# A change to a kernel

A Trainium2 kernel in raw Bass. Each change is traced through the code before it is run; then its result is given, and at the end why.

## The inputs

From the reference program:

~~~python
D_MODEL = 1024
BATCH = 1
SEQ = 512
DEPTH = 2
N_HEADS = 16
HEAD_DIM = D_MODEL // N_HEADS
N_KV_HEADS = 4
GROUP = N_HEADS // N_KV_HEADS
ROT_DIM = HEAD_DIM // 4
ROPE_THETA = 500000.0
WINDOW = 128
BLOCK = 128
CONV_WIDTH = D_MODEL
CONV_K = 3
D_FF = -(-8 * D_MODEL // (3 * 256)) * 256
Q_W = N_HEADS * HEAD_DIM
KV_W = N_KV_HEADS * HEAD_DIM
IN_COLS = Q_W + 2 * KV_W + 3 * CONV_WIDTH + 2 * D_MODEL
RMS_EPS = 1e-6
NEG_INF = -1e30
DEPTH_2 = 1
HEAD_DIM_2 = 64
N_MIXERS = 4
N_HEADS_TOTAL = D_MODEL // HEAD_DIM_2
HPM = N_HEADS_TOTAL // N_MIXERS
GW = HPM * HEAD_DIM_2
MIX_WIDTH = GW * N_MIXERS
DIFF_QK_DIM = HEAD_DIM_2 // 2
D_FF_2 = 2816
CONV_WIDTH_2 = 3
NUM_BUCKETS = 32
MAX_EXACT = NUM_BUCKETS // 2
MAX_DISTANCE = 128
N_BIAS_HEADS = 2 * HPM
Q_BLOCK = 128
CMP_LEN = 32
CMP_STRIDE = 16
SEL_LEN = 64
N_SEL = 16
WINDOW_2 = 512
FORCED_SCORE = 1.0e4
NEG = -1.0e30
EPS = 1e-6
P_IN = sum(SPLIT_SIZES)
_drawn_inputs = setup_inputs
def setup_inputs(seed=0):
    out = dict(first_inputs(seed))
    for name, value in second_inputs(seed + 1).items():
        if name != "x":
            out[name + "_2"] = value
    return out
def setup_inputs(seed=0):
    import zlib
    import numpy as np
    out = dict(_drawn_inputs(seed))
    spreads = {}
    factors = {'attn_sink': 8.0,
     'rel_bias_2': 4.963,
     'ada_b_2': 5.37,
     'norm_mix_g_2': 8.0,
     'norm_ffn_g_2': 8.0,
     'diff_qnorm_g_2': 8.0,
     'diff_knorm_g_2': 8.0,
     'diff_lambda_2': 29.287,
     'diff_subln_g_2': 51.162,
     'fox_qnorm_g_2': 8.0,
     'fox_knorm_g_2': 8.0,
     'fox_b_f_2': 47.147,
     'nsa_qnorm_g_2': 8.0,
     'nsa_knorm_g_2': 8.0,
     'nsa_pe_2': 3.017,
     'ffn_conv_b_2': 24.115}
    for name, (base, spread) in spreads.items():
        noise = np.random.default_rng([zlib.crc32(name.encode()), seed]).standard_normal(out[name].shape)
        drawn = base * np.exp(spread * noise) if base else spread * noise
        out[name] = __import__('jax').numpy.asarray(drawn.astype(out[name].dtype))
    for name, factor in factors.items():
        out[name] = (out[name] * factor).astype(out[name].dtype)
    return out
~~~

## The kernel

This version passes the check below. Parts that the changes do not touch are left out, as marked.

~~~python
from contextlib import ExitStack
import concourse.bass as bass
from concourse import mybir
F32 = mybir.dt.float32
F32R = mybir.dt.float32r
ALU = mybir.AluOpType
ACT = mybir.ActivationFunctionType
AX = mybir.AxisListType
P = 128
S = 512
D = 1024
KT = D // P
# ... lines 13 to 63 left out
        elif name[0] == "down" and name[3] == 2 and name[2] < ADA_DOWN:
            out.append(("ada", 24 * name[1] + KT + ADA_UP + name[2]))
    return out
PROJ = [("z", 8), ("z", 10), ("v2", 4), ("z", 9), ("z", 11), ("fg",), ("z", 4), ("z", 6), ("v2", 5), ("v2", 2), ("z", 5),
# ... lines 68 to 73 stand in the diff
TILE.update({("mixedb", o): TILE["mixed", o] for o in range(KT)})
PART = {"mixed": (0, 6), "mixedb": (6, KT)}
Q_TILE = {"diff": 0, "fox": 4, "stick": 8, "slc": 12, "win": 12}
PAIR = {"diff": 0, "fox": 2, "stick": 4, "slc": 6, "win": 6}
def k_tile(kind, j):
    return {"diff": 2 + j, "fox": 6 + j, "stick": 10 + j, "slc": 14, "win": 15}[kind]
# ... lines 80 to 84 left out
N = {name: i for i, name in enumerate(GEMM)}
# ... lines 86 to 94 left out
    at = 0
# ... lines 96 to 111 left out
    at = 0
# ... lines 113 to 116 left out
N_CONST = _ccols([("ident", P), ("mean", P), ("bo64", P), ("qmask", 2), ("qmask4", 4), ("kvmask", 2),
                  ("onehot", 4), ("rowvalid", 4)])
AUX1 = {"cos": 0, "sin": S, "band": 2 * S, "rot": 2 * S + 384}
AUX2 = {"flip": 0, "bo32": P, "sneg": 2 * P, "s01": 3 * P}
# ... lines 121 to 123 left out
BAND_W = [256, 384, 384, 256]
BAND_OFF = [0, 256, 640, 1024]
BAND_START = [0, 0, 128, 256]
# ... lines 127 to 135 left out
VALUES = [("turn", 0), ("turn", 1), ("pv", 0), ("turn", 2), ("pv", 1), ("turn", 3), ("pv", 2), ("pv", 3)]
GROUP = ("group",)
def band_order():
    def scores(p, q):
        return [("scores", p, q)] + ([("sink", p)] if q == QT - 1 else []) if p < KT else []
    g, out = [GROUP], []
    for q in range(QT):
        out += scores(0, q) + g * 2
    out += g * 3 + [("den", 0)]
    for p in range(KT):
        out += g * 7 + [("turn", p, 0)] + g * 2 + [("turn", p, 1)] + g + [("pv", p, 0)] + scores(p + 1, 0) + g * 2
        out += [("turn", p, 2)] + g + [("pv", p, 1)] + scores(p + 1, 1) + g * 2
        out += [("turn", p, 3)] + g + [("pv", p, 2)] + scores(p + 1, 2) + g * 2
        out += [("pv", p, 3), ("keep", p)] + scores(p + 1, 3)
# ... lines 150 to 153 left out
def second_order():
    beside = {24 + 6 * j + 4: [("vector", j)] for j in range(4)}
    beside.update({50: [("forget",)], 53: [("gates",)], 62: [("factor", 0)], 64: [("factor", 1)]})
    out, at = [], [24]
    def groups(n):
        for _ in range(n):
            out.append(GROUP)
# ... lines 161 to 175 stand in the diff
        if UNITS[u][0] == "diff":
            out.append(("oround", u))
    groups(3)
    for q in range(QT):
# ... lines 180 to 197 stand in the diff
    def __init__(self):
        self.sems, self.count, self.points = {}, {}, {}
    def up(self, sem, *names, by=1):
        self.count[sem] = self.count.get(sem, 0) + by
        for name in names:
            assert self.points.get(name, (sem, self.count[sem])) == (sem, self.count[sem]), name
            self.points[name] = sem, self.count[sem]
        return self.sems.get(sem), by
    def at(self, *name):
        if not self.sems:
            return None, 1
        sem, value = self.points[name]
        return self.sems[sem], value
# ... lines 211 to 220 left out
class Mem:
    def __init__(self, nc, ctx):
        lo = (nc.sbuf_base + 63) // 64 * 64
        self.end = lo
        def sb(name, shape, dt=F32, offset=None):
# ... lines 226 to 239 left out
        self.KK = sb("KT", [P, 2, S])
# ... lines 241 to 243 left out
        self.MH = sb("MH", [P, KT, S], F32R, offset=r0 + 4 * K16)
        self.ML = sb("ML", [P, KT, S], F32R, offset=r0 + 5 * K16)
# ... lines 246 to 264 left out
            t = sb(name, shape, dt, offset=h["at"])
# ... lines 266 to 293 left out
        self.acc, self.sb, self.ptb, self.ob, self.misc = ps[0:3], ps[2:4], ps[4:6], ps[6], ps[7]
# ... lines 295 to 298 left out
        self.bo32, self.bo64 = self.AUX[:, AUX2["bo32"]:AUX2["bo32"] + P], self.const("bo64", P)
# ... lines 300 to 303 left out
        self.turned = [[self.PT[:, 0:384], self.PT[:, 384:768]], [self.PT[:, 768:1152], self.PB[:, 0:384]]]
        self.both = [self.SCR[:, 2 * CAUSAL_OFF[q]:2 * CAUSAL_OFF[q] + 2 * CAUSAL_W[q]] for q in range(QT)]
        self.causal = [[self.both[q][:, a * CAUSAL_W[q]:(a + 1) * CAUSAL_W[q]] for q in range(QT)] for a in range(2)]
        self.second = [[self.SOFT[:, 896 * a + 384 * (q % 2):896 * a + 384 * (q % 2) + CAUSAL_W[q]] for q in range(QT)]
                       for a in range(2)]
# ... lines 309 to 331 left out
    def z(self, z):
        return self.Z2[:, z if z < 4 else z + 4 if z < 8 else z - 4 if z < 12 else z - 8, :]
    def v2(self, i):
        return self.V2[:, {2: 0, 3: 1, 4: 2, 5: 3, 0: 4, 1: 5, 6: 6}[i], :, :]
    def strip(self, kind, j, a, w):
        if kind == "diff":
            return self.STRIP[:, 2 * j + a, 0:w][:, ::-1]
        if kind == "fox":
            return self.STRIP[:, 4, 0:w][:, ::-1]
        return self.WINN[:, 2 * j + a, WN - S:WN - S + w][:, ::-1]
def tensor_program(e, m, c):
# ... lines 343 to 347 left out
    def later(*runs):
        state["late"] += runs
# ... lines 350 to 352 left out
    def chunk(name, hi_x, lo_x, k0=0, nk=KT, ready=None, ks=None):
        n, b, several = N[name], BANK[name], name[0] in ("down", "down2", "phi")
        first, tile = not several or name[-1] == 0, name[:-1] if several else name
        last = not several or name[-1] == (N_PHI - 1 if name[0] == "phi" else 2)
        s, r, bank = n % SPLIT, PLACE[name] % RING, m.acc[b][:, :]
        ks = list(range(nk)) if ks is None else ks
        for k in ks:
            if k in LATE_AT:
                late()
            if k == ks[0]:
                e.wait_ge(*c.at("lo", n))
                if first:
                    if state["acc"][b] is not None:
                        e.wait_ge(*c.at("acc_free", *state["acc"][b]))
                    state["acc"][b] = tile
            if ready is not None:
                ready(k)
            hi, lo = m.WH[:, s, k, :], m.WL[:, r, k, :]
            if name[0] == "phi":
                e.matmul(bank[:, 0:P], hi, m.KPHL[:, k0 + k, :], start=first and k == 0, stop=False)
                mm = e.matmul(bank[:, 0:64], lo, hi_x[:, k0 + k, :], start=False, stop=last and k == nk - 1)
            else:
                e.matmul(bank, hi, hi_x[:, k0 + k, :], start=first and k == ks[0], stop=False)
                e.matmul(bank, hi, lo_x[:, k0 + k, :], start=False, stop=False)
                mm = e.matmul(bank, lo, hi_x[:, k0 + k, :], start=False, stop=last and k == ks[-1])
            if k == ks[-1]:
                mm.then_inc(*c.up("chunk_done", ("done", n)))
            yield
    def whole(steps):
        for _ in steps:
            pass
# ... lines 384 to 390 left out
    def three_chunks(one, two, three, v=None):
# ... lines 392 to 414 left out
    def qkv(l):
        ready = h_ready("mix", l)
# ... lines 417 to 425 left out
    def modulate(idx):
        take_misc("mod", idx)
        e.wait_ge(*c.at("ada_sum", idx))
        e.matmul(m.misc[:, 0:1], m.MP[:, :], m.ONEB[:, :], start=True, stop=True).then_inc(*c.up("mod_mm", ("mod_mm", idx)))
    def convolution(l):
        for pair in range(KT):
# ... lines 432 to 434 left out
    def take_scores(bank, *use):
        if state["sb"][bank] is not None:
            e.wait_ge(*c.at("sb_free", *state["sb"][bank]))
        state["sb"][bank] = use
    def band(l, what, pair, q=0):
        t, hp = pair % 2, (l, pair)
        half = [slice(0, 64), slice(64, P)]
        if what == "scores":
            w, k0 = BAND_W[q], BAND_START[q]
            e.wait_ge(*c.at("roped", "q", l, pair))
            for a in range(2):
                take_scores(a, hp, q, a)
            for a in range(2):
                e.matmul(m.sb[a][:, 0:w], m.ZQ[half[a], pair, P * q:P * q + P], m.KK[half[a], t, k0:k0 + w],
                         start=True, stop=True).then_inc(*c.up("scored", ("scored", hp, q, a)))
        elif what == "turn":
            k = q
            blocks = [x for x in range(QT) if abs(x - k) <= 1]
            for a in range(2):
                e.wait_ge(*c.at("pn", hp, a, max(blocks)))
# ... lines 455 to 461 left out
                tr.then_inc(*c.up("turned", ("turned", hp, k, a)))
        elif what == "pv":
# ... lines 464 to 469 left out
            for a in range(2):
                mm = e.matmul(m.ob[half[a], BAND_START[k]:BAND_START[k] + w], m.V1[:, t, k, half[a]],
                              m.turned[k % 2][a][:, 0:w], start=k == 0, stop=k == QT - 1, skip_group_check=True)
            mm.then_inc(*c.up("valued", ("pv", hp, k)))
    def convolution_and_band(l):
        gemm = convolution(l)
        for what, *which in CONV_ORDER:
            if what == "group":
                next(gemm)
# ... lines 479 to 482 left out
    def gates(l):
        for j in range(KT):
            whole(chunk(("ga", l, j), m.HH, m.HL))
            if j:
                later(lambda: None, lambda j=j: modulate(l * 24 + j - 1))
# ... lines 488 to 492 left out
    def mean_of_out(r):
        take_misc("om", r)
        e.wait_ge(*c.at("sq_sum", r))
        e.matmul(m.misc[:, :], m.const("mean", P), m.SQA, start=True, stop=False)
# ... lines 497 to 507 stand in the diff
        three_chunks(*(chunk(name, m.HH, m.HL, ready=ready) for name in (("gate", l, 0), ("up", l, 0), ("gate", l, 1))),
                     2 * l + 1)
        whole(chunk(("up", l, 1), m.HH, m.HL))
        for j in range(2, FT):
            whole(chunk(("gate", l, j), m.HH, m.HL))
            if j % 2 == 0 and j <= 2 * ADA_UP:
                later(lambda: None, lambda j=j: modulate(l * 24 + KT + j // 2 - 1))
            whole(chunk(("up", l, j), m.HH, m.HL))
    def down(l):
        for o in range(KT):
            whole(chunk(("down", l, o, 0), m.FH, m.FL,
                        ready=(lambda k: e.wait_ge(*c.at("f", l, k))) if o == 0 else None))
            whole(chunk(("down", l, o, 1), m.FH, m.FL, k0=KT,
                        ready=(lambda k: e.wait_ge(*c.at("f", l, KT + k))) if o == 0 else None))
            if o < ADA_DOWN:
                later(lambda: None, lambda o=o: modulate(l * 24 + KT + ADA_UP + o))
            whole(chunk(("down", l, o, 2), m.FH, m.FL, k0=2 * KT, nk=FT - 2 * KT,
                        ready=(lambda k: e.wait_ge(*c.at("f", l, 2 * KT + k))) if o == 0 else None))
# ... lines 526 to 534 left out
    def normed(z, mat):
        take_misc("zn", z)
        e.wait_ge(*c.at("z_sq", z))
        e.matmul(m.misc[:, :], mat, m.sq2[NORMED.index(z) % 2], start=True, stop=True).then_inc(*c.up("mean_done", ("zn", z)))
    def turn_v2(i):
        take_misc("v2", i)
        e.wait_ge(*c.at("v2_raw", i))
        for q in range(QT):
            tr = e.transpose(m.misc[:, P * q:P * q + P], m.V2RAW[:, P * q:P * q + P], m.ident)
        tr.then_inc(*c.up("v_turned", ("v2_turned", i)))
# ... lines 545 to 551 stand in the diff
        for name in PROJ[3:]:
            yield from chunk(name, m.HH, m.HL)
            after_projection(name)
        for name in BESIDE:
            if name[0] == "mixed":
                yield from chunk(name, m.O2H, m.O2L, nk=6, ready=mixed_ready if name[1] == 0 else None)
# ... lines 558 to 577 left out
    def decay_factor(i):
        take_misc("factor", i)
        e.wait_ge(*c.at("decay_scan"))
        e.wait_ge(*c.at("selected"))
# ... lines 582 to 605 stand in the diff
                    *c.up("scored", ("scored", u, q, a, 0)))
    def turn(u, k):
        for a in range(2):
            e.wait_ge(*c.at("pn", u, QT - 1, a))
# ... lines 610 to 612 left out
            for x in range(k, QT):
                tr = e.transpose(m.ptb[a][:, P * (x - k):P * (x - k) + P], m.causal[a][x][:, P * k:P * k + P], m.ident)
            tr.then_inc(*c.up("turned", ("turned", u, k, a)))
    def outputs(kind, j):
        return m.acc[NSA_BANK] if PAIR[kind] == 6 and j else m.ob
    def pv(u, k):
        kind, j = UNITS[u]
        bank = outputs(kind, j)
        first = k == 0 and kind != "win"
        if first and bank is m.ob:
            e.wait_ge(*c.at("o_free", *state["o"]))
            state["o"] = "h", PAIR[kind] + j
        elif first:
# ... lines 626 to 633 left out
        for a in range(2):
            mm = e.matmul(bank[half[a], P * k:S], m.v2(i)[:, k, half[int(kind == "win") if nsa else a]],
                          m.turned2[k % 2][a][:, 0:S - P * k], start=first, stop=k == QT - 1 and not nsa,
                          skip_group_check=True)
        mm.then_inc(*c.up("valued", ("pv", u, k)))
    def compressed(what, j):
        if what == "cscores":
            for a in range(2):
                take_scores(a, "c", j, a)
            for a in range(2):
                for q in range(QT):
                    mm = e.matmul(m.sb[a][:, 32 * q:32 * q + 32], m.z(12 + j)[half[a], P * q:P * q + P], m.KC[half[a], 0:32],
                                  start=True, stop=True, skip_group_check=True)
                mm.then_inc(*c.up("scored", ("scored", "c", j, a)))
        elif what == "cturn":
            e.wait_ge(*c.at("cnormal", j))
            for a in range(2):
# ... lines 651 to 655 left out
                tr.then_inc(*c.up("turned", ("turned", "c", j, a)))
        elif what == "cvalue":
# ... lines 658 to 660 left out
            for a in range(2):
                mm = e.matmul(bank[half[a], :], m.VC[:, :], m.turnedc[a][0:32, :], start=False, stop=True,
                              skip_group_check=True)
            mm.then_inc(*c.up("valued", ("pv", "c", j)))
    def compression(step):
        if step == 1:
            take_misc("kcn")
            e.wait_ge(*c.at("kc_sq"))
            e.matmul(m.misc[:, 0:32], m.bo64, m.sq2[0][:, 0:32], start=True, stop=True).then_inc(*c.up("mean_done", ("kcn",)))
# ... lines 670 to 672 left out
    def normed_o(u):
        take_misc("on", u)
        e.wait_ge(*c.at("o_sq", u))
        e.matmul(m.misc[:, :], m.bo64, m.O2HF[:, PAIR["diff"] + UNITS[u][1], :], start=True, stop=True).then_inc(
# ... lines 677 to 702 left out
        elif what in ("cscores", "cturn", "cvalue"):
# ... lines 704 to 713 left out
    for o in range(KT):
        whole(chunk(("down2", o, 0), m.FH, m.FL, ready=(lambda k: e.wait_ge(*c.at("f", 2, k))) if o == 0 else None))
        whole(chunk(("down2", o, 1), m.FH, m.FL, k0=KT,
                    ready=(lambda k: e.wait_ge(*c.at("f", 2, KT + k))) if o == 0 else None))
        whole(chunk(("down2", o, 2), m.FH, m.FL, k0=2 * KT, nk=FT - 2 * KT,
                    ready=(lambda k: e.wait_ge(*c.at("f", 2, 2 * KT + k))) if o == 0 else None))
def scalar_program(e, m, c):
    state = {"late": []}
    def later(*runs):
        state["late"] += runs
# ... lines 724 to 736 left out
    def chunk(name, done=None, nk=KT, split_at=0):
        for k in range(nk):
            if k == split_at:
                split_hi(N[name] + AHEAD)
            if k in LATE_AT:
                late()
            if k == nk - 1 and done is not None:
                e.wait_ge(*c.at("done", N[name]))
                done()
            yield
    def whole(steps):
        for _ in steps:
            pass
# ... lines 750 to 754 left out
    def rstd(out, use, n=S, free_after=True):
        e.wait_ge(*c.at(*use))
        e.activation(out, m.misc[:, 0:n], ACT.Ln, bias=m.EPSB[:, :]).then_inc(*c.up("norm", ("misc_free", *use)))
        e.wait_ge(*c.at("misc_free", *use))
        return e.activation(out, out, ACT.Exp, scale=-0.5)
# ... lines 760 to 764 left out
    def qkv(l):
# ... lines 766 to 771 left out
        first = N["k", l, 0]
# ... lines 773 to 782 left out
        for pair in range(KT):
# ... lines 784 to 787 left out
    def band(l, what, pair, q=0):
        hp = l, pair
        col = lambda group, a, q=0, n=1: m.ST[:, 8 * group + 4 * a + q:8 * group + 4 * a + q + n]
        if what == "scores":
            for a in range(2):
                dst = m.band[a][q]
                e.wait_ge(*c.at("minimum", hp, q, a))
                e.activation(dst, dst, ACT.Exp, bias=col(0, a, q), scale=-1.0, accum_out=col(1, a, q)).then_inc(
                    *c.up("exponent", ("p", hp, q, a)))
        elif what == "sink":
            for a in range(2):
                e.activation(col(2, a, 0, QT), col(0, a, 0, QT), ACT.Exp, bias=m.small("sink", l * 16 + 2 * pair + a)).then_inc(
                    *c.up("exponent", *([("sink", hp)] if a else [])))
        elif what == "turn":
            k, w = q, BAND_W[q]
            for a in range(2):
                before = (l, pair, k - 2) if k >= 2 else (l, pair - 1, k + 2) if pair else (l - 1, KT - 1, k + 2)
                if before[0] >= 0:
                    e.wait_ge(*c.at("pv", before[:2], before[2]))
                e.wait_ge(*c.at("turned", hp, k, a))
                e.activation(m.turned[k % 2][a][:, 0:w], m.ptb[a][:, 0:w], ACT.Copy).then_inc(
                    *c.up("pt_even", ("pt", hp, k, a)))
        elif what == "keep":
            e.wait_ge(*c.at("pv", hp, QT - 1))
# ... lines 812 to 821 left out
    def sigmoid(l, j, slot):
        dst = m.CV[:, slot * S:slot * S + S]
        e.wait_ge(*c.at("gate_in", l, j, slot))
        e.activation(dst, dst, ACT.Sigmoid).then_inc(*c.up("gate", ("gate", l, j, slot)))
    def cut_mix(l, j):
        e.wait_ge(*c.at("mix_sum", l, j))
        e.activation(m.MH[:, j, :], m.tmp[3], ACT.Copy).then_inc(*c.up("mix_hi", ("mix_hi", l, j)))
# ... lines 829 to 842 left out
    def add_out(r, first, gain=None):
        split_hi(first + 2)
        rstd(m.RB, ("om", r)).then_inc(*c.up("norm", ("rb", r)))
# ... lines 846 to 860 left out
    def ffn(l):
        sil = lambda j: m.CV[:, j % 2 * S:j % 2 * S + S]
        first = N["gate", l, 0]
# ... lines 864 to 871 left out
        for j in range(2, FT):
            whole(chunk(("gate", l, j)))
            later(lambda j=j: silu(l, j))
# ... lines 875 to 888 left out
    e.activation(m.CS[:, :], m.small("c", 0, KT), ACT.Silu).then_inc(*c.up("norm", ("cond",)))
# ... lines 890 to 898 left out
    def write_h(shift, stage):
        for k in range(KT):
            e.wait_ge(*c.at("h_in", stage, k))
            e.activation(m.HH[:, k, :], m.tmp[k % 4], ACT.Identity, bias=shift(k)).then_inc(*c.up("h_hi", ("h_hi", stage, k)))
    rstd(m.RB, ("xm", 4)).then_inc(*c.up("norm", ("rb", "mix2")))
    write_h(lambda k: m.MOD[:, k:k + 1], "mix2")
    e.wait_ge(*c.at("lam_in"))
    e.activation(m.ST[:, 54:56], m.ST[:, 52:54], ACT.Exp).then_inc(*c.up("norm", ("lam_exp",)))
    def bias_vector(j):
        n = BV // 4
        e.wait_ge(*c.at("bv_mm", j))
        e.activation(m.BVS[0:9, BV - n * j - n:BV - n * j], m.misc[0:9, 0:n][:, ::-1], ACT.Copy, scale=-1.0).then_inc(
            *c.up("bias", ("misc_free", "bv", j)))
# ... lines 912 to 917 left out
    def normed(z):
        i = NORMED.index(z)
        if i >= 2:
            e.wait_ge(*c.at("z", NORMED[i - 2]))
        rstd(m.rstd2[i % 2], ("zn", z)).then_inc(*c.up("norm", ("z_rstd", z)))
    def v2_raw(name):
        before = [x[1] for x in PROJ if x[0] == "v2"]
        at = before.index(name[1])
# ... lines 926 to 930 left out
        at0 = 0 if name[0] == "kvc" else S
        e.wait_ge(*c.at("bv_mm", 3))
        e.activation(m.CV[:, at0:at0 + S], m.acc[BANK[name]][:, :], ACT.Copy).then_inc(
            *c.up("kept", name, ("acc_free", *name)))
# ... lines 935 to 941 stand in the diff
            yield from chunk(name, lambda: kept(name))
        else:
            yield from chunk(name)
    def projections():
# ... lines 946 to 949 left out
    def forget():
# ... lines 951 to 953 left out
        e.activation(m.CUM[:, :], m.CUM[:, :], ACT.Exp, scale=-1.0).then_inc(*c.up("decay_act", ("decay_exp",)))
        e.wait_ge(*c.at("decay_exp"))
        e.activation(m.CUM[:, :], m.CUM[:, :], ACT.Ln, bias=m.ONEB[0:4, :]).then_inc(*c.up("decay_act", ("decay_ln",)))
    def gates_exp():
        e.wait_ge(*c.at("gates_turned"))
        e.activation(m.GT, m.misc[:, :].rearrange("p (t c) -> p t c", t=QT)[:, :, 4:16], ACT.Exp, scale=-1.0).then_inc(
            *c.up("bias", ("misc_free", "gt"), ("gates_exp",)))
    def decay_factor(i):
        e.wait_ge(*c.at("factor_mm", i))
        if i == 2:
            for a in range(2):
                e.wait_ge(*c.at("scored", 2, QT - 1, a, 0))
        e.wait_ge(*c.at("selected"))
        e.activation(m.FL2[:, :] if i else m.FR[:, :], m.misc[:, :], ACT.Identity, bias=m.OFFSET[i]).then_inc(
            *c.up("bias", ("misc_free", "factor", i), ("factor", i)))
# ... lines 969 to 972 left out
    def compression(step):
# ... lines 974 to 976 left out
        elif step == 1:
            e.wait_ge(*c.at("kcn"))
            out = m.rstd2[0][:, 0:32]
            e.activation(out, m.misc[:, 0:32], ACT.Ln, bias=m.EPSB[:, :]).then_inc(*c.up("norm", ("misc_free", "kcn")))
            e.wait_ge(*c.at("misc_free", "kcn"))
# ... lines 982 to 996 stand in the diff
                e.wait_ge(*c.at("turned", u - 1, q, a))
            e.wait_ge(*c.at("scored", u, q, a, 0))
            e.activation(m.causal[a][q], m.sb[a][:, 0:w], ACT.Copy).then_inc(*c.up("soft", ("sb_free", u, q, a, 0)))
        t, soft = m.both[q], m.soft[q]
        if q >= 2 or u:
            e.wait_ge(*c.at("less_tail", *((u, q - 2) if q >= 2 else (u - 1, q + 2))))
        e.wait_ge(*c.at("sb_free", u, q, 1, 0))
        e.activation(soft, t, ACT.Abs).then_inc(*c.up("soft", ("soft_abs", u, q)))
        e.wait_ge(*c.at("soft_abs", u, q))
        e.activation(soft, soft, ACT.Exp, scale=-1.0).then_inc(*c.up("soft", ("soft_exp", u, q)))
        e.wait_ge(*c.at("soft_exp", u, q))
        e.activation(soft, soft, ACT.Ln, bias=m.ONEB[:, :]).then_inc(*c.up("soft", ("soft", u, q)))
    def stick_normed(u, q):
        t = m.both[q]
        e.wait_ge(*c.at("log_weight", u, q))
        e.activation(t, t, ACT.Exp).then_inc(*c.up("soft", ("pn", u, q, 0), ("pn", u, q, 1)))
    reader = {}
    def turn(u, k):
        w = S - P * k
        for a in range(2):
            if k % 2 in reader:
                e.wait_ge(*c.at("pv", *reader[k % 2]))
            e.wait_ge(*c.at("turned", u, k, a))
            e.activation(m.turned2[k % 2][a][:, 0:w], m.ptb[a][:, 0:w], ACT.Copy).then_inc(*c.up("pt_even", ("pt", u, k, a)))
        reader[k % 2] = u, k
    def compressed(what, j):
        if what == "cscores":
# ... lines 1024 to 1026 left out
            e.activation(tc, tc, ACT.Exp, scale=-1.0).then_inc(*c.up("exponent", ("c_exp", j)))
        elif what == "cturn":
            for a in range(2):
                if j:
                    e.wait_ge(*c.at("pv", "c", 0))
                e.wait_ge(*c.at("turned", "c", j, a))
                e.activation(m.turnedc[a][0:32, :], m.ptb[a][0:32, :], ACT.Copy).then_inc(*c.up("pt_even", ("pt", "c", j, a)))
    def keep(u):
        kind, j = UNITS[u]
        pair = PAIR[kind] + j
        e.wait_ge(*c.at("pv", u, QT - 1))
        if pair >= 6:
            e.wait_ge(*c.at("pv", "c", j))
        if kind == "diff":
# ... lines 1041 to 1048 left out
    def normed_o(u):
        rstd(m.O2HF[:, UNITS[u][1], :], ("on", u)).then_inc(*c.up("norm", ("o_rstd", u)))
    def rounded_o(u):
        j = UNITS[u][1]
# ... lines 1053 to 1059 left out
    for what, *which in SECOND_ORDER:
        if what == "group":
            next(gemm)
# ... lines 1063 to 1086 left out
        elif what in ("cscores", "cturn"):
# ... lines 1088 to 1097 left out
    rstd(m.RB, ("om", 4)).then_inc(*c.up("norm", ("rb", "ffn2")))
# ... lines 1099 to 1122 left out
        later(lambda j=j: silu2(j))
# ... lines 1124 to 1131 left out
def vector_program(e, m, c):
    state = {"late": []}
    def later(*runs):
        state["late"] += runs
# ... lines 1136 to 1146 left out
    def chunk(name, done=None, nk=KT, split_at=0, column=None):
        for k in range(nk):
            if k == split_at:
                split_lo(N[name] + AHEAD)
            if k in LATE_AT:
                late()
            if k == COLUMN_AT and column is not None:
                modulation(column)
            if k == nk - 1 and done is not None:
                e.wait_ge(*c.at("done", N[name]))
                done()
            yield
    def whole(steps):
        for _ in steps:
            pass
# ... lines 1162 to 1168 left out
    def rope_raw(dst, *name):
        scale = -(64 ** -0.5) if name[0] == "k" else 1.0
# ... lines 1171 to 1187 left out
    def qkv(l):
# ... lines 1189 to 1193 left out
        first = N["k", l, 0]
# ... lines 1195 to 1262 left out
        for pair in range(KT):
# ... lines 1264 to 1267 left out
    def band(l, what, pair, q=0):
        hp = l, pair
        col = lambda group, a, q=0, n=1: m.ST[:, 8 * group + 4 * a + q:8 * group + 4 * a + q + n]
        if what == "scores":
            b0 = AUX1["band"] + (P if q == 0 else 0)
            for a in range(2):
                w, dst, sink = BAND_W[q], m.band[a][q], l * 16 + 2 * pair + a
# ... lines 1275 to 1320 left out
        e.tensor_tensor(m.tmp[3], m.CV[:, 0:S], m.CV[:, S:2 * S], ALU.add).then_inc(*c.up("mix", ("mix_sum", l, j)))
# ... lines 1322 to 1336 left out
    def add_out(r, first, gain_post, gain_next=None):
        before = None
# ... lines 1339 to 1367 left out
        e.tensor_tensor(sil, sil, bank_of("up", l, j), ALU.mult).then_inc(
            *c.up("f_in", ("f_in", l, j), ("acc_free", "up", l, j)))
# ... lines 1370 to 1373 left out
    def ffn(l):
        first = N["gate", l, 0]
        split_lo(first + 3)
        e.wait_ge(*c.at("rx", 2 * l + 1))
        e.wait_ge(*c.at("done", first))
# ... lines 1379 to 1417 left out
    def write_h(gain, shift, stage, v):
        def lo(k):
            e.wait_ge(*c.at("h_hi", stage, k))
            e.scalar_tensor_tensor(m.HL[:, k, :], m.tmp[k % 4], shift(k), m.HH[:, k, :].bitcast(F32),
                                   ALU.add, ALU.subtract).then_inc(*c.up("h_lo", ("h", stage, k)))
# ... lines 1423 to 1429 left out
    e.tensor_tensor(m.MOD[:, :], m.MOD[:, :], m.small("ada_b", 0, 48), ALU.add).then_inc(*c.up("mod", ("mod",)))
    e.wait_ge(*c.at("mod"))
    e.scalar_tensor_tensor(m.GS[:, 0:KT], m.MOD[:, KT:2 * KT], 1.0, m.small("g_mix2", 0, KT), ALU.add, ALU.mult).then_inc(
        *c.up("mod"))
    e.scalar_tensor_tensor(m.GS[:, KT:2 * KT], m.MOD[:, 4 * KT:5 * KT], 1.0, m.small("g_ffn2", 0, KT),
                           ALU.add, ALU.mult).then_inc(*c.up("mod", ("gains",)))
# ... lines 1436 to 1442 left out
    for j in range(2):
# ... lines 1444 to 1450 left out
        e.tensor_reduce(m.ST[:, 52 + j:53 + j], m.ST[:, 0:32], AX.X, ALU.add).then_inc(
# ... lines 1452 to 1455 left out
    e.tensor_scalar(NLAM, NLAM, -LAM_INIT, None, ALU.add).then_inc(*c.up("lam"))
    e.tensor_scalar(GSUB, m.small("g_sub"), 1.0 - LAM_INIT, None, ALU.mult).then_inc(*c.up("lam", ("lam",)))
    scaled = {}
    for i, (name, scale) in enumerate((("g_dq", 32 ** -0.5), ("g_fq", 64 ** -0.5), ("g_nq", 64 ** -0.5))):
        scaled[name] = m.ST[:, 56 + i:57 + i]
        e.tensor_scalar(scaled[name], m.small(name), -scale, None, ALU.mult).then_inc(*c.up("lam", ("scaled", name)))
# ... lines 1462 to 1479 left out
    for j in range(2):
        e.tensor_tensor(m.OFFSET[1 + j], ones(32 + 2 * j, 1), ones(96 + 2 * j + 1, 1), ALU.add).then_inc(*c.up("select"))
    e.tensor_tensor(m.CST[:, 0:4], ones(0, 4), ones(64, 4), ALU.add).then_inc(*c.up("select", ("ones_of_keys",)))
    e.wait_ge(*c.at("ones_of_keys"))
    e.tensor_reduce(m.OFFSET[0], m.CST[:, 0:4], AX.X, ALU.add).then_inc(*c.up("select", ("selected",)))
# ... lines 1485 to 1491 left out
    def normed(z):
        gain = gain_of(z)
        e.wait_ge(*c.at("z_rstd", z))
        e.scalar_tensor_tensor(m.z(z), m.z(z), gain, m.rstd2[NORMED.index(z) % 2], ALU.mult, ALU.mult).then_inc(
            *c.up("z_out", ("z", z)))
    def v2_turned(i):
        e.wait_ge(*c.at("v2_turned", i))
        e.tensor_copy(m.v2(i), m.misc[:, :].rearrange("p (t c) -> p t c", t=QT)).then_inc(
            *c.up("v_in", ("misc_free", "v2", i)))
    def projection(name):
# ... lines 1502 to 1508 stand in the diff
        else:
            yield from chunk(name)
    def projections():
# ... lines 1512 to 1518 left out
    def mixed_part(o):
        e.scalar_tensor_tensor(m.xT[:, o, :], bank_of("mixed", o), m.MOD[:, 2 * KT + o:2 * KT + o + 1], m.xT[:, o, :],
                               ALU.mult, ALU.add).then_inc(*c.up("x_part", ("x_part", o), ("acc_free", "mixed", o)))
    def forget():
        e.wait_ge(*c.at("fg"))
        e.tensor_scalar(m.NC[:, :], m.FG[0:4, :], m.SM[0:4, _small["b_f"]:_small["b_f"] + 1], None, ALU.add).then_inc(
            *c.up("decay", ("forget",)))
    def decay():
# ... lines 1527 to 1530 left out
        e.tensor_tensor(m.CUM[:, :], m.CUM[:, :], m.NC[:, :], ALU.add).then_inc(*c.up("decay", ("decay_sum",)))
        e.wait_ge(*c.at("decay_sum"))
        e.tensor_tensor_scan(m.NC[:, :], m.CUM[:, :], m.CUM[:, :], 0.0, ALU.add, ALU.bypass).then_inc(
            *c.up("decay", ("decay_scan",)))
    def sigmoid_of_gates():
        gates = m.AUX[:, N_AUX2 + 128:N_AUX2 + 176]
        e.wait_ge(*c.at("gates_exp"))
        e.tensor_scalar(gates, gates, 1.0, None, ALU.add).then_inc(*c.up("gt", ("gates_sum",)))
        e.wait_ge(*c.at("gates_sum"))
        e.reciprocal(gates, gates).then_inc(*c.up("gt", ("gt",)))
    def compression_input(step):
        if step == 0:
# ... lines 1543 to 1545 left out
            for l0 in (0, 16):
                e.tensor_tensor(m.KP[:, l0:l0 + 16, 0:31], m.CV[:, l0:l0 + 496].rearrange("p (n b) -> p b n", b=16),
                                m.small("pe", l0, 16).unsqueeze(2).to_broadcast([P, 16, 31]), ALU.add).then_inc(
# ... lines 1549 to 1564 left out
    def compression(step):
        if step == 0:
# ... lines 1567 to 1570 left out
            e.tensor_tensor(m.KC[:, 0:64], m.KC[:, 0:64], both[:, 64:P], ALU.add).then_inc(
# ... lines 1572 to 1574 left out
            e.scalar_tensor_tensor(m.KC[:, 0:32], m.KC[:, 0:32], m.small("g_nkc"), m.rstd2[0][:, 0:32],
                                   ALU.mult, ALU.mult).then_inc(*c.up("kc", ("kc",)))
            e.wait_ge(*c.at("vc_turned"))
            e.tensor_copy(m.VC[:, :], m.misc[0:32, 0:64]).then_inc(*c.up("kc", ("misc_free", "vc")))
# ... lines 1579 to 1602 stand in the diff
            e.wait_ge(*c.at("p", u, q, a, 0))
        e.reciprocal(RECS(q, 0), SUMS(q, 0)).then_inc(*c.up("normal", ("rec", u, q)))
        e.wait_ge(*c.at("rec", u, q))
        if PAIR[kind] == 6:
# ... lines 1607 to 1612 left out
        for a in range(2):
            t = m.causal[a][q]
            e.tensor_scalar(t, t, RECS(q, 0)[:, a:a + 1], None, ALU.mult).then_inc(*c.up("normal", ("pn", u, q, a)))
    def diff_normed(u, q):
# ... lines 1617 to 1623 left out
        for a in range(2):
            t = m.causal[a][q]
            e.tensor_scalar(t, t, RECS(q, 0)[:, a:a + 1], None, ALU.mult).then_inc(*c.up("normal", ("first", u, q, a)))
        for a in range(2):
            t = m.causal[a][q]
            e.wait_ge(*c.at("first", u, q, a))
            e.scalar_tensor_tensor(t, m.second[a][q], RECS(q, 1)[:, a:a + 1], t, ALU.mult, ALU.add).then_inc(
                *c.up("normal", ("pn", u, q, a)))
    def stick_weights(u, q):
# ... lines 1633 to 1637 left out
        e.scalar_tensor_tensor(sp, t, 0.0, sp, ALU.max, ALU.add).then_inc(*c.up("stick", ("sp", u, q)))
# ... lines 1639 to 1643 left out
        for a in range(2):
            back = sp[:, a * w:(a + 1) * w][:, ::-1]
            e.tensor_tensor_scan(back, back, back, 0.0, ALU.add, ALU.bypass).then_inc(
# ... lines 1647 to 1651 left out
        e.tensor_tensor(end, end, twice(m.AUX[:, AUX2["sneg"]:AUX2["sneg"] + P]), ALU.add).then_inc(
            *c.up("stick", ("log_weight", u, q)))
    def keep(u):
        kind, j = UNITS[u]
        pair = PAIR[kind] + j
        if kind == "diff":
# ... lines 1658 to 1679 left out
    def compressed(what, j):
        at = 2 * P * j
        tc = m.CV[:, at:at + 2 * P].rearrange("p (g n) -> p g n", n=32)
        low, total, rec = (m.CST[:, 8 * i:8 * i + 8] for i in range(3))
        if what == "cscores":
# ... lines 1685 to 1687 left out
            for a in range(2):
                e.wait_ge(*c.at("scored", "c", j, a))
                e.tensor_tensor(m.CV[:, at + P * a:at + P * a + P], m.sb[a][:, 0:P], m.CMPB[:, 2 * j + a, :], ALU.add).then_inc(
                    *c.up("compressed", ("sb_free", "c", j, a)))
            e.wait_ge(*c.at("sb_free", "c", j, 1))
# ... lines 1693 to 1695 left out
        elif what == "cnorm":
            e.wait_ge(*c.at("c_exp", j))
            e.tensor_reduce(total, tc, AX.X, ALU.add).then_inc(*c.up("compressed", ("c_sum", j)))
# ... lines 1699 to 1740 left out
        elif what in ("cscores", "cnorm"):
            compressed(what, *which)
    whole(gemm)
    def mixed_out(o):
        e.wait_ge(*c.at("x_part", o))
        e.scalar_tensor_tensor(m.xT[:, o, :], bank_of("mixedb", o), m.MOD[:, 2 * KT + o:2 * KT + o + 1], m.xT[:, o, :],
                               ALU.mult, ALU.add).then_inc(*c.up("x_new", ("x", 5, o), ("acc_free", "mixedb", o)))
# ... lines 1748 to 1803 left out
        for pair in range(KT):
# ... lines 1805 to 1972 left out
    def tiles(name, v, at=0):
# ... lines 1974 to 2004 left out
        for half in (0, 8):
# ... lines 2006 to 2042 left out
~~~

## The check

Each version is built for the chip and then run in the instruction-level simulator with its race detector on. The run must end, and the outputs must be finite and agree with the reference within bounds. A version can fail by a data race, a semaphore race, a deadlock, NaN or inf, wrong values, a read of memory that it has not written, or a refusal by the build. The simulator fills memory that was never written with NaN and refuses most reads of bytes that still belong to an earlier tile.

## Change 1, to the kernel above

~~~diff
--- before.py
+++ after.py
@@ -68,6 +68,7 @@
         ("z", 7), ("v2", 3), ("z", 0), ("z", 2), ("v2", 0), ("z", 1), ("z", 3), ("v2", 1), ("kvc",), ("z", 12), ("z", 14),
         ("v2", 6), ("z", 15), ("z", 13)]
 NORMED = [name[1] for name in PROJ if name[0] == "z" and not 8 <= name[1] < 12]
+NORM_LATE = {z: [lambda: None] for z in range(4, 8)}
 UNITS = [("stick", 0), ("stick", 1), ("fox", 0), ("fox", 1), ("diff", 0), ("diff", 1),
          ("slc", 0), ("win", 0), ("slc", 1), ("win", 1)]
 BESIDE = ([("mixed", o) for o in range(3)] + [("phi", j) for j in range(4)] + [("mixed", o) for o in range(3, KT)])
@@ -161,15 +162,18 @@
             at[0] += 1
             out.extend(beside.get(at[0], []))
     def scores(u, q):
-        return [("scores", u, q)] if u < len(UNITS) else []
+        return [("scores", u, q, 0)] if u < len(UNITS) else []
+    def second_map(u, q):
+        return [("scores", u, q, 1)] if u < len(UNITS) and UNITS[u][0] == "diff" else []
     def norm(u, q):
         return [("norm", u, q)] if u < len(UNITS) else []
     def values(u, gaps, more={}):
         n, pair = u + 1, [("keep", u)] if UNITS[u][0] in ("stick", "fox", "diff") else []
-        parts = [[("turn", u, 0)], [("turn", u, 1)], [("pv", u, 0)] + scores(n, 0), [("turn", u, 2)],
-                 [("pv", u, 1)] + scores(n, 1) + norm(n, 0), [("turn", u, 3)], [("pv", u, 2)] + scores(n, 2) + norm(n, 1),
-                 [("pv", u, 3)] + pair + scores(n, 3) + norm(n, 2),
-                 ([("onorm", u)] if UNITS[u][0] == "diff" else []) + norm(n, 3)]
+        parts = [[("turn", u, 0)], [("turn", u, 1)], [("pv", u, 0)] + scores(n, 0), second_map(n, 0) + [("turn", u, 2)],
+                 [("pv", u, 1)] + scores(n, 1) + norm(n, 0), second_map(n, 1) + [("turn", u, 3)],
+                 [("pv", u, 2)] + scores(n, 2) + norm(n, 1),
+                 second_map(n, 2) + [("pv", u, 3)] + pair + scores(n, 3) + norm(n, 2),
+                 second_map(n, 3) + ([("onorm", u)] if UNITS[u][0] == "diff" else []) + norm(n, 3)]
         for i, (part, gap) in enumerate(zip(parts, gaps)):
             out.extend(part + more.get(i, []))
             groups(gap)
@@ -180,18 +184,18 @@
         out.extend(scores(0, q) + (norm(0, q - 1) if q else []))
         groups(3)
     out.extend(norm(0, 3))
-    groups(4)
+    groups(12)
     values(0, [2, 2, 4, 2, 4, 2, 4, 4, 7])
     values(1, [1, 1, 3, 1, 3, 1, 4, 4, 8])
-    values(2, [1, 1, 3, 1, 3, 1, 3, 4, 7], {0: [("factor", 2)]})
-    values(3, [1, 1, 3, 1, 3, 1, 4, 4, 8])
-    values(4, [1, 1, 3, 1, 3, 1, 4, 4, 8])
+    values(2, [1, 1, 2, 1, 2, 1, 3, 4, 5], {0: [("factor", 2)]})
+    values(3, [1, 1, 2, 2, 2, 2, 2, 4, 6])
+    values(4, [1, 1, 2, 2, 2, 2, 4, 4, 8])
     values(5, [2, 2, 3, 1, 3, 1, 3, 3, len(PROJ) * KT - at[0] - 18])
     values(6, [3, 1, 3, 1, 3, 1, 2, 2, 2], {0: [("kp", 0)], 2: [("kp", 1)], 4: [("kp", 2)]})
-    values(7, [4, 2, 5, 2, 5, 2, 4, 4, 4])
+    values(7, [3, 2, 4, 2, 4, 2, 3, 4, 8])
     values(8, [2, 1, 2, 1, 2, 1, 1, 1, 1], {0: [("kc", 0)], 1: [("kc", 1)], 3: [("kc", 2)], 5: [("cscores", 0)], 7: [("cnorm", 0)],
-                        8: [("cscores", 1), ("cturn", 0), ("cnorm", 1), ("cvalue", 0), ("keep", 8 - 1)]})
-    values(9, [3, 1, 3, 1, 3, 1, 2, 2, 2], {1: [("cturn", 1)], 4: [("cvalue", 1)], 7: [("keep", 9)]})
+                        8: [("cscores", 1), ("cturn", 0), ("cnorm", 1)]})
+    values(9, [3, 1, 3, 1, 3, 1, 2, 2, 2], {0: [("cvalue", 0), ("keep", 7)], 1: [("cturn", 1)], 4: [("cvalue", 1)], 7: [("keep", 9)]})
     return out
 SECOND_ORDER = second_order()
 class Tally:
@@ -497,11 +501,16 @@
         e.wait_ge(*c.at("sq_out", r, KT - 1))
         e.matmul(m.misc[:, :], m.const("mean", P), m.tmp[1], start=False, stop=True).then_inc(*c.up("mean_done", ("om", r)))
     def out_of_mixers(l):
-        for o in range(KT):
-            whole(chunk(("out", l, o), m.MH, m.ML,
-                        ready=(lambda k: e.wait_ge(*c.at("mix", l, k))) if o == 0 else None))
-            if o == 0:
-                later(lambda: None, lambda: modulate(l * 24 + KT - 1))
+        ready = lambda k: e.wait_ge(*c.at("mix", l, k))
+        first, second = (chunk(("out", l, o), m.MH, m.ML, ready=ready) for o in range(2))
+        for two in (first, second):
+            for k in range(KT - 1):
+                next(two)
+        whole(first)
+        whole(second)
+        later(lambda: None, lambda: modulate(l * 24 + KT - 1))
+        for o in range(2, KT):
+            whole(chunk(("out", l, o), m.MH, m.ML))
         mean_of_out(2 * l)
     def ffn(l):
         ready = h_ready("ffn", l)
@@ -545,7 +554,7 @@
     def after_projection(name):
         if name[0] == "z" and name[1] in NORMED:
             z = name[1]
-            later(lambda: normed(z, m.bo32 if z < 4 else m.bo64))
+            later(*NORM_LATE.get(z, []), lambda: normed(z, m.bo32 if z < 4 else m.bo64))
         elif name[0] == "v2":
             later(lambda: turn_v2(name[1]))
     def projections():
@@ -582,24 +591,23 @@
         e.matmul(m.misc[:, :], m.SELECT[i], m.NC[:, :], start=True, stop=True).then_inc(*c.up("bias_mm", ("factor_mm", i)))
     half = [slice(0, 64), slice(64, P)]
     NSA_BANK = 1 - BANK["phi", 0]
-    def scores(u, q):
+    def scores(u, q, x):
         kind, j = UNITS[u]
         w, rows, zq, zk = CAUSAL_W[q], slice(P * q, P * q + P), Q_TILE[kind] + j, k_tile(kind, j)
-        if q == 0:
+        if q == 0 and x == 0:
             e.wait_ge(*c.at("z", zq))
             e.wait_ge(*c.at("z", zk))
             if u == 0:
                 e.wait_ge(*c.at("acc_free", "v2", 4))
             if kind == "fox":
                 e.wait_ge(*c.at("factor", 1 + j))
-        for x in range(2 if kind == "diff" else 1):
-            for a in range(2):
-                take_scores(a, u, q, a, x)
-            for a in range(2):
-                part = slice(64 * a + 32 * x, 64 * a + 32 * x + 32) if kind == "diff" else half[a]
-                mm = e.matmul(m.sb[a][:, 0:w], m.z(zq)[part, rows], m.z(zk)[part, 0:w], start=True, stop=kind != "fox")
-                if kind != "fox":
-                    mm.then_inc(*c.up("scored", ("scored", u, q, a, x)))
+        for a in range(2):
+            take_scores(a, u, q, a, x)
+        for a in range(2):
+            part = slice(64 * a + 32 * x, 64 * a + 32 * x + 32) if kind == "diff" else half[a]
+            mm = e.matmul(m.sb[a][:, 0:w], m.z(zq)[part, rows], m.z(zk)[part, 0:w], start=True, stop=kind != "fox")
+            if kind != "fox":
+                mm.then_inc(*c.up("scored", ("scored", u, q, a, x)))
         if kind == "fox":
             for a in range(2):
                 e.matmul(m.sb[a][:, 0:w], m.FL2[half[a], rows], m.FR[half[a], 0:w], start=False, stop=True).then_inc(
@@ -935,7 +943,7 @@
     def projection(name):
         if name[0] == "z" and name[1] in NORMED:
             yield from chunk(name, lambda: square_z(name[1]))
-            later(lambda: normed(name[1]))
+            later(*NORM_LATE.get(name[1], []), lambda: normed(name[1]))
         elif name[0] == "v2":
             yield from chunk(name, lambda: v2_raw(name))
         elif name[0] in ("kvc", "fg"):
@@ -982,15 +990,14 @@
             e.activation(out, out, ACT.Exp, scale=-0.5).then_inc(*c.up("norm", ("kc_rstd",)))
     MINC = lambda q, x, a: m.ST[:, 4 * q + 2 * x + a:4 * q + 2 * x + a + 1]
     SUMC = lambda q, x, a: m.ST[:, 16 + 4 * q + 2 * x + a:16 + 4 * q + 2 * x + a + 1]
-    def scores(u, q):
+    def scores(u, q, x):
         kind, w = UNITS[u][0], CAUSAL_W[q]
         if kind != "stick":
-            for x in range(2 if kind == "diff" else 1):
-                for a in range(2):
-                    dst = m.second[a][q] if x else m.causal[a][q]
-                    e.wait_ge(*c.at("minimum", u, q, a, x))
-                    e.activation(dst, dst, ACT.Exp, bias=MINC(q, x, a), scale=-1.0, accum_out=SUMC(q, x, a)).then_inc(
-                        *c.up("exponent", ("p", u, q, a, x)))
+            for a in range(2):
+                dst = m.second[a][q] if x else m.causal[a][q]
+                e.wait_ge(*c.at("minimum", u, q, a, x))
+                e.activation(dst, dst, ACT.Exp, bias=MINC(q, x, a), scale=-1.0, accum_out=SUMC(q, x, a)).then_inc(
+                    *c.up("exponent", ("p", u, q, a, x)))
             return
         for a in range(2):
             if u:
@@ -1502,7 +1509,7 @@
         if name[0] == "z":
             yield from chunk(name, lambda: z_raw(name[1]))
             if name[1] in NORMED:
-                later(lambda: normed(name[1]))
+                later(*NORM_LATE.get(name[1], []), lambda: normed(name[1]))
         elif name[0] == "v2":
             yield from chunk(name)
             later(lambda: v2_turned(name[1]))
@@ -1579,24 +1586,23 @@
     MINC = lambda q, x, a: m.ST[:, 4 * q + 2 * x + a:4 * q + 2 * x + a + 1]
     SUMS = lambda q, x: m.ST[:, 16 + 4 * q + 2 * x:16 + 4 * q + 2 * x + 2]
     RECS = lambda q, x: m.ST[:, 32 + 4 * q + 2 * x:32 + 4 * q + 2 * x + 2]
-    def scores(u, q):
+    def scores(u, q, x):
         kind, j = UNITS[u]
         w = CAUSAL_W[q]
         if kind == "stick":
             return
-        if q == 0:
+        if q == 0 and x == 0:
             e.wait_ge(*c.at("loaded", {"diff": "win1", "fox": "win2"}.get(kind, "win0")))
-        for x in range(2 if kind == "diff" else 1):
-            for a in range(2):
-                dst = m.second[a][q] if x else m.causal[a][q]
-                if x and q >= 2:
-                    e.wait_ge(*c.at("pn", u, q - 2, a))
-                elif x == 0:
-                    e.wait_ge(*c.at("turned", u - 1, q, a))
-                e.wait_ge(*c.at("scored", u, q, a, x))
-                e.tensor_tensor_reduce(dst, m.sb[a][:, 0:w], m.strip(kind, j, a, w), 1.0, 3e38, ALU.add, ALU.min,
-                                       MINC(q, x, a)).then_inc(
-                    *c.up("minimum", ("minimum", u, q, a, x), ("sb_free", u, q, a, x)))
+        for a in range(2):
+            dst = m.second[a][q] if x else m.causal[a][q]
+            if x and q >= 2:
+                e.wait_ge(*c.at("pn", u, q - 2, a))
+            elif x == 0:
+                e.wait_ge(*c.at("turned", u - 1, q, a))
+            e.wait_ge(*c.at("scored", u, q, a, x))
+            e.tensor_tensor_reduce(dst, m.sb[a][:, 0:w], m.strip(kind, j, a, w), 1.0, 3e38, ALU.add, ALU.min,
+                                   MINC(q, x, a)).then_inc(
+                *c.up("minimum", ("minimum", u, q, a, x), ("sb_free", u, q, a, x)))
     def softmax_normed(u, q):
         kind, j = UNITS[u]
         for a in range(2):
~~~

### Trace

1. Hunks in order.
 - `NORM_LATE` gives z 4..7 one empty late entry.
 - `second_order` splits `("scores", u, q)` into map 0 and a diff-only map 1, changes gap counts, and moves `("cvalue", 0)` and `("keep", 7)` from `values(8)` to `values(9)`.
 - `out_of_mixers` interleaves chunks out 0 and out 1 and delays one `modulate`.
 - `after_projection` and the ACT and Vector `projection` insert the empty entry (misc bank, `sq2`, `rstd2`).
 - `scores` on PE, ACT and Vector takes `x` (banks `m.sb[a]`; `causal`, `second`; `scored`, `minimum`, `sb_free`, `p`).

2. Group totals. Does the gemm generator still receive the right number of steps? Start 24, then 3 + 4·3 = 39, and `groups(12)` gives 51 (old 43).
 - Units 0 and 1 add 31 and 26: 82, then 108 (old 100).
 - Unit 2 adds 20 (128; old 24, 124). Unit 3 adds 22 (150; old 26, 150). Unit 4 adds 26 (176; old 176).
 - `values(5)` spends 2+2+3+1+3+1+3+3 = 18, and its last gap is 200-176-18 = 6, ending at 200 = 25·8.
 - Unit 6 adds 18 (218). Unit 7 new is 3+2+4+2+4+2+3+4+8 = 32, the same as the old 4+2+5+2+5+2+4+4+4.
 - Units 8 and 9 add 12 and 18: 280 = 200 + 8·6 + 4·8. The counts agree.

3. Are a unit's operands projected before PE waits on them, given that PE itself must still run that projection?
 - Unit 1 scores fall at 55, and z 11 ends at 40.
 - Fox 0 scores fall at 84: z 6 is chunk 7 (56..63), so its norm sits in the following chunk or soon after.
 - Fox 1 falls at 110: z 7 is chunk 11 (88..95).
 - Diff 0 falls at 130: z 2 ends at 120. Diff 1 falls at 152: z 3 ends at 144 and its late work lies in 144..151.
 - Slc 0 falls at 180, as before.
 - The pv positions 84, 110, 130, 152 follow v2 5 (72), v2 2 (80), v2 3 (104) and v2 0 (128).
 The schedule leaves each producer in front of its consumer.

4. Split maps, diff unit n = 4, values of unit 3. The emitted order is scores(4,0,0); group; scores(4,0,1), turn(3,2); pv(3,1), scores(4,1,0), norm(4,0); scores(4,1,1), turn(3,3); pv(3,2), scores(4,2,0), norm(4,1); scores(4,2,1), pv(3,3), keep, scores(4,3,0), norm(4,2); scores(4,3,1), onorm if diff, norm(4,3). Each norm q comes after map 1 of q on every engine. For q=2 the Vector wait `e.wait_ge(*c.at("pn", u, q - 2, a))` names pn(4,0), produced two parts earlier by the same program; for q=3, pn(4,1), also earlier. No cycle there.

5. Does a bank get overwritten between the maps? `take_scores(a, u, q, a, x)` waits `sb_free` of the last use. For (4,0,a,1) that is (4,0,a,0), raised by the Vector `tensor_tensor_reduce` issued in the previous part. For (4,1,a,0) it is (4,0,a,1). Vector at (4,2,a,0) waits `turned`(3,2,a), and PE issued turn(3,2) before scores(4,2,0). At (4,3,a,0) it waits turned(3,3,a), issued before too. Both directions of the handshake are kept.

6. `second[a][q]` reuses slot q % 2. When unit 5 writes second for q=0, could unit 4's q=2 data still be read? Vector's map 0 of (5,0) waited `turned`(4,0,a), which PE issues only after `e.wait_ge(*c.at("pn", u, QT - 1, a))` for unit 4. `pn` increments come from Vector in order, so pn(4,2) is behind it. ACT's exponent on that slot preceded pn. The reuse is ordered.

7. `MINC` and `SUMC` have distinct columns for q, x, a. ACT waits `minimum` under the same four indices, and Vector diff norm follows. The lines 1617-1623 holding its `p` waits are left out but unchanged. Stick receives only x=0, and the returns in the ACT and Vector `scores` remain. The dispatcher lines that pass `*which` are left out; nothing printed contradicts a third argument.

8. The empty entry. Is the misc order still common to the engines? PE, ACT and Vector each add `[noop, normed]` for z 4..7 at the same chunk end. The number of slots in `LATE_AT` is left out. With two per chunk, z 4 pops noop and normed inside chunk z 6, z 5 inside z 7, z 7 inside v2 3, and v2 work starts with an empty list. With a single slot, PE's list would carry v2 entries that ACT's lacks and the two could drift; the printed code does not show that value, though `k in LATE_AT` tests a collection. `sq2` and `rstd2` alternate, and ACT waits `z` of index i-2, already popped. Factors at 62 and 64 stay at the same chunk position on all engines.

9. The moved `cvalue`. PE order becomes cturn 0, turn(9,0), cvalue 0, turn(9,1), cturn 1. ACT executes cturn 0 (`pt` c 0), turn(9,0), then keep(7), which waits `pv` c 0; PE issues cvalue 0 without needing keep(7). ACT turn(9,0) waits pv of reader (8,2), issued earlier. `turnedc` is rewritten for j=1 only after `pv` c 0. Bank `ob` is not reused by units 8 and 9, since `outputs` sends j=1 to `m.acc[NSA_BANK]`. The `valued` order pv(8,3), c 0, pv(9,0) is the same as before. This closes.

10. `out_of_mixers`. Out 0 runs k=0..6, out 1 k=0..6, then each k=7. Both pass `ready`, so MH and ML are guarded per k. `chunk_done` still rises for out 0 first. Out 1 waits its `lo` and its bank's previous `acc_free`; these come from work ahead of out 0's completion, provided splits run at least one chunk ahead. `split_hi(first + 2)` in `add_out` points to two. The `BANK` table is left out; consecutive chunks sharing a bank would make the second `start` clear bits that the Trainium skill's PSUM page says belong to the whole bank. `take` logic would then wait on an `acc_free` from out 0 and hang. Out 0 and out 1 already need distinct banks for evacuation overlap, so this is unlikely.

11. The delayed `modulate(l * 24 + KT - 1)` now pops in out 2 instead of out 1. Its Vector reader is left out. PE reaches out 2 with `lo` split during out 0, so a reader sitting in out 1 would still be served.

12. Weighing. No printed line yields a certain fault. The riskiest new access is map 1 writing `second[a][q]` apart from map 0, closed by the `pn` wait for q >= 2 and by `turned` of the previous unit for q < 2. What remains is a hang through the left-out late slots or `BANK` values. The forecast is that the version passes.

Verdict before the run: it passes the check (chance of passing: 80 in 100).

### Result

The version passed the check. It also gave the right result on a Trainium2 chip.

## Why change 1 passed

A near version deadlocked:

~~~text
DeadlockException: Deadlock detected!
simulate(): machine quiescent with 12 timeline(s) still parked — deadlock:
  Core 0: DVE waits for PE, PE waits for DVE.
  Core 0: DVE is stuck at I-17771 (CustomDveAnt, kernel.py:1602): scored (Sem120) is 192 and must be >= 193. PE I-11255 (Matmult, kernel.py:607) would add 1, but comes 1 instruction after I-11254, where PE is stuck; 35 more instructions would add to it.
  Core 0: PE is stuck at I-11254 (EventSemaphore, just before kernel.py:607): z_out (Sem169) is 9 and must be >= 10. DVE I-17776 (TensorScalarPtr, kernel.py:1501) would add 1, but comes 5 instructions after I-17771, where DVE is stuck; 2 more instructions would add to it.
[cut]
~~~

From that version to this one:

~~~diff
--- before.py
+++ after.py
@@ -69,4 +69,5 @@
         ("v2", 6), ("z", 15), ("z", 13)]
 NORMED = [name[1] for name in PROJ if name[0] == "z" and not 8 <= name[1] < 12]
+NORM_LATE = {z: [lambda: None] for z in range(4, 8)}
 UNITS = [("stick", 0), ("stick", 1), ("fox", 0), ("fox", 1), ("diff", 0), ("diff", 1),
          ("slc", 0), ("win", 0), ("slc", 1), ("win", 1)]
@@ -554,5 +555,5 @@
         if name[0] == "z" and name[1] in NORMED:
             z = name[1]
-            later(lambda: None, lambda: normed(z, m.bo32 if z < 4 else m.bo64))
+            later(*NORM_LATE.get(z, []), lambda: normed(z, m.bo32 if z < 4 else m.bo64))
         elif name[0] == "v2":
             later(lambda: turn_v2(name[1]))
@@ -943,5 +944,5 @@
         if name[0] == "z" and name[1] in NORMED:
             yield from chunk(name, lambda: square_z(name[1]))
-            later(lambda: None, lambda: normed(name[1]))
+            later(*NORM_LATE.get(name[1], []), lambda: normed(name[1]))
         elif name[0] == "v2":
             yield from chunk(name, lambda: v2_raw(name))
@@ -1509,5 +1510,5 @@
             yield from chunk(name, lambda: z_raw(name[1]))
             if name[1] in NORMED:
-                later(lambda: None, lambda: normed(name[1]))
+                later(*NORM_LATE.get(name[1], []), lambda: normed(name[1]))
         elif name[0] == "v2":
             yield from chunk(name)
~~~

The tightest place is the first slc unit. `values(5)` starts at group 176, and two gaps of 2 put `scores(6, 0, 0)` at 180. There PE runs `e.wait_ge(*c.at("z", zk))` with zk = 14. z 14 is entry 21 of `PROJ`, so its chunk fills groups 168 to 175, and its norm can only run as late work of the next chunk, four steps of which are done by 180. `NORM_LATE = {z: [lambda: None] for z in range(4, 8)}` with `NORM_LATE.get(..., [])` gives z 14 no empty entry, so its norm takes the first late slot, at the same position as in the passing kernel.

The near version put `lambda: None` before every norm. Its message fits: z_out must reach 10, and z 14 is the tenth name in `NORMED`, with z 15 and z 13 as the "2 more". The norm that would add it (I-17776) stands five instructions behind the DVE reduction stuck on `scored` (I-17771). PE's score matmul is behind the z_out wait, so each waits for the other. The second slot therefore falls after 180, likely in that same chunk; `LATE_AT` is left out. z 4 to 7 can afford the empty entry: z 6 ends at 64 for scores at 84, z 7 at 96 for scores at 110. The rule, from the code and the message, is that in-order programs must emit the norm before the scores that need it.

The trace in hindsight. The forecast was right. Step 4 has two small miscounts that leave its conclusion standing. In `values(3)`, norm(4,0) is in the fifth part and scores(4,2,1) in the eighth, so pn(4,0) comes three parts earlier, not two. The gap after scores(4,0,0) there is two groups, not one. The group sums of step 2 recount correctly, and steps 2 and 3 carry the result. Step 3 left the deciding place at "Slc 0 falls at 180, as before": true, but z 14 ending at 176 was not set against it. Step 8 named only z 4 to 7 and missed that z 14's lack of an empty entry is what matters.

Steps 8, 10 and 11 rested on left-out `LATE_AT`, `BANK` and the modulate reader, and step 10 guessed from `split_hi(first + 2)`. Step 2's `4·8` for phi also rests on lines left out. The pass settles the doubts about late slots, the out 0 and out 1 banks and the delayed `modulate`; the chip run also gave the right result.

To carry over. When deferred work shares a schedule with its consumers, set each producer's late slot against the group at which its first consumer is emitted on every in-order engine. Test the smallest margin even if its position did not move.
